# A change to a kernel

A Trainium2 kernel in raw Bass. Each change is traced through the code before it is run; then its result is given, and at the end why.

## The inputs

From the reference program:

~~~python
D_MODEL = 1024
BATCH = 1
SEQ = 256
DEPTH = 2
N_HEADS = 8
HEAD_DIM = 64
QK_WIDTH = 2 * N_HEADS * HEAD_DIM
V_WIDTH = N_HEADS * 2 * HEAD_DIM
Q_BLOCK = 128
ATTN_SCALE = HEAD_DIM ** -0.5
CONV_WIDTH = 31
D_FF = 3584
N_EXPERTS = 8
TOP_K = 2
PLE_DIM = 256
N_EVEN = (DEPTH + 1) // 2
N_ODD = DEPTH // 2
NORM_EPS = 1e-6
LN_EPS = 1e-5
kernel_name = 'hybrid_diffattn_conformer_moe_ple'
~~~

The reference program's inputs, by name, type and shape:

~~~text
x: float32 [1, 256, 1024]
p: float32 [2, 1, 256, 256]
mix_norm_g: float32 [2, 1024]
ffn_norm_g: float32 [2, 1024]
attn_w_qkv: float32 [1, 1024, 3072]
attn_w_o: float32 [1, 1024, 1024]
attn_g_q: float32 [1, 2, 64]
attn_g_k: float32 [1, 2, 64]
attn_lam_q1: float32 [1, 64]
attn_lam_k1: float32 [1, 64]
attn_lam_q2: float32 [1, 64]
attn_lam_k2: float32 [1, 64]
attn_g_sub: float32 [1, 128]
conv_w_pw1: float32 [1, 1024, 2048]
conv_b_pw1: float32 [1, 2048]
conv_w_dw: float32 [1, 31, 1024]
conv_b_dw: float32 [1, 1024]
conv_ln_g: float32 [1, 1024]
conv_ln_b: float32 [1, 1024]
conv_w_pw2: float32 [1, 1024, 1024]
conv_b_pw2: float32 [1, 1024]
ffn_w_gate: float32 [1, 1024, 3584]
ffn_w_up: float32 [1, 1024, 3584]
ffn_w_down: float32 [1, 3584, 1024]
moe_w_router: float32 [1, 1024, 8]
moe_b_router: float32 [1, 8]
moe_w_gate: float32 [1, 8, 1024, 3584]
moe_w_up: float32 [1, 8, 1024, 3584]
moe_w_down: float32 [1, 8, 3584, 1024]
ple_w_proj: float32 [2, 256, 1024]
ple_norm_g: float32 [2, 1024]
ple_gate_norm_g: float32 [2, 1024]
ple_w_gate: float32 [2, 1024, 1024]
~~~

## The kernel

This version passes the check below. Parts that the changes do not touch are left out, as marked.

~~~python
from contextlib import ExitStack
import concourse.bass as bass
from concourse import mybir
F32 = mybir.dt.float32
F32R = mybir.dt.float32r
I32 = mybir.dt.int32
ACT = mybir.ActivationFunctionType
ALU = mybir.AluOpType
AX = mybir.AxisListType.X
P = 128
CW = 512
UNIT = 2 * CW
# ... lines 13 to 15 left out
CG = 32
RING = 14
SPLIT = 4
def program(nc, x, p, mix_norm_g, ffn_norm_g, attn_w_qkv, attn_w_o, attn_g_q, attn_g_k,
# ... lines 20 to 24 left out
    _, S, D = x.shape
    T = S // P
    KT = D // P
    FF = ffn_w_gate.shape[2]
    STEPS = FF // CW
    NE = moe_w_router.shape[2]
# ... lines 31 to 39 left out
    EXTRA = P // 4
# ... lines 41 to 52 left out
    U_FFN = U_WO + 4 * NO
    JOB = 3 * STEPS * 4
    U_PROJ0 = U_FFN + JOB - 4
# ... lines 56 to 65 left out
    with ExitStack() as ctx:
# ... lines 67 to 71 left out
        whi = sb("weight_hi", [P, SPLIT, UNIT], F32R)
        wlo = sb("weight_lo", [P, SPLIT, UNIT], F32R)
# ... lines 74 to 76 left out
        ones = sb("ones", [P, P])
# ... lines 78 to 86 left out
        taps, mask, upper, wr, wr2, lamv, ident4 = overlay(
# ... lines 88 to 93 left out
        pnat1, pTlo1 = overlay(("p_rows_1", [P, T, 2 * P], F32), ("p_T_lo_1", [P, 2, S], F32R))
# ... lines 95 to 97 left out
        ahi, alo = overlay(("act_hi", [P, KT, S], F32R), ("act_lo", [P, KT, S], F32R))
# ... lines 99 to 116 left out
        _, pThi1 = overlay(("before_p_T_hi_1", [P, 2 * T * CW + 4 * P], F32), ("p_T_hi_1", [P, 2, S], F32R))
# ... lines 118 to 123 left out
        emb, _, sgm, gbc, pThi, pTlo = overlay(
# ... lines 125 to 138 left out
        ps = ctx.enter_context(nc.psum_tensor("psum", [P, 8, CW], F32))
# ... lines 140 to 157 left out
        unit_used = sem("unit_used")
# ... lines 159 to 184 left out
        alo_done = sem("alo_done")
# ... lines 186 to 203 left out
        silu_done = sem("silu_done")
# ... lines 205 to 207 left out
        hTlo_done = sem("hTlo_done")
        pT_ready = sem("pT_ready")
        pThi_done = sem("pThi_done")
        pTlo_done = sem("pTlo_done")
# ... lines 212 to 236 left out
        cnt_ready = sem("counts_ready")
# ... lines 238 to 272 left out
        dve_seq = sem("dve_seq")
# ... lines 274 to 295 left out
            def to(self, n):
                while self.next < n:
                    self.one(self.next, self.j)
                    self.next += 1
# ... lines 300 to 308 left out
            def step(self, ins):
                self.wait(self.add(ins))
# ... lines 311 to 320 left out
        def _(sp):
# ... lines 322 to 331 left out
            def feed_forward(first, wg, wu, wd, j=None, proj=None):
                def rows(at, s):
# ... lines 334 to 358 left out
            def expert(first, wg, wu, wd, j=None):
# ... lines 360 to 365 left out
                def rows(s):
# ... lines 367 to 422 left out
        def _(pool):
            pool.memset(ident[:, :], 0.0).then_inc(pool_seq, 1)
            pool.memset(mask[:, :], 0.0).then_inc(pool_seq, 1)
            pool.memset(ones[:, :], 1.0).then_inc(pool_seq, 1)
# ... lines 427 to 435 left out
            for i, src in enumerate((attn_lam_q1, attn_lam_k1, attn_lam_q2, attn_lam_k2)):
                pool.dma_start(lamv[:, i, :], src.broadcast_to([P, HD])).then_inc(late_in, 16)
            pool.dma_start(wr[:, :, :], moe_w_router[0].rearrange("(t p) e -> p t e", p=P)).then_inc(late_in, 16)
            pool.dma_start(rbias[:, :], moe_b_router.broadcast_to([P, NE])).then_inc(late_in, 16)
            def embedding_inputs(i):
# ... lines 441 to 443 left out
                pool.dma_start(gbc[:, :], ple_norm_g[i:i + 1, :].broadcast_to([P, D])).then_inc((p_in, g_in)[i], 16)
# ... lines 445 to 447 left out
            pool.dma_start(cT[:, 0:4, 0:2 * P], conv_b_pw2[0:1, :].rearrange("a (c n) -> a c n", c=4)
                           .broadcast_to([P, 4, 2 * P])).then_inc(b_in, 16)
            pool.wait_ge(alo_done, 24)
            pool.dma_start(ysb[:, :], ffn_norm_g[1:2, :].broadcast_to([P, D])).then_inc(g_in, 16)
# ... lines 452 to 454 left out
        def _(pe):
            def wait_unit(u, j):
                pe.wait_ge(lo_done, after(u + 1, JOB, j))
            def three(dst, ahi_, alo_, bhi_, blo_, first, last, **kw):
                pe.matmul(dst, ahi_, bhi_, start=first, stop=False, **kw)
                pe.matmul(dst, ahi_, blo_, start=False, stop=False, **kw)
                return pe.matmul(dst, alo_, bhi_, start=False, stop=last, **kw)
            def linear_unit(u, i, banks, tiles, j=None, ah=ahi, al=alo):
                wait_unit(u, j)
                s = u % SPLIT
                for k in range(2):
                    kt = 2 * i + k
                    cols = slice(k * CW, (k + 1) * CW)
                    for t in range(tiles):
                        rows = slice(t * P, (t + 1) * P)
                        last = three(ps[:, banks + t, :], ah[:, kt, rows], al[:, kt, rows],
                                     whi[:, s, cols], wlo[:, s, cols], kt == 0, kt == KT - 1)
                last.then_inc(unit_used, 1)
            def linear_tiles(first, banks, j):
                for t in range(T):
                    rows = slice(t * P, (t + 1) * P)
                    for i in range(4):
# ... lines 477 to 479 left out
                        for k in range(2):
                            kt, cols = 2 * i + k, slice(k * CW, (k + 1) * CW)
                            ins = three(ps[:, banks + t, :], ahi[:, kt, rows], alo[:, kt, rows],
                                        whi[:, u % SPLIT, cols], wlo[:, u % SPLIT, cols], kt == 0, kt == KT - 1)
                        if t == T - 1:
                            ins.then_inc(unit_used, 1)
                    if t == 0:
                        ins.then_inc(tile_done, 1)
            def transpose_half(src, half, banks=4):
                for b in range(2):
                    bank = banks + 2 * half + b
# ... lines 491 to 497 left out
            def x_transpose(update, half, banks=4):
                pe.wait_ge(x_half, 2 * (update - 1) + half + 1)
                transpose_half(xres, half, banks)
            def linear(u0, c0, chunks, stage, update=None):
                for c in range(chunks):
                    if c0 + c >= 2:
                        pe.wait_ge(chunk_free, c0 + c - 1)
                    for i in range(4):
                        if c == 0:
                            pe.wait_ge(alo_done, 4 * stage + i + 1)
                        linear_unit(u0 + 4 * c + i, i, 2 * ((c0 + c) % 2), T)
                        if update is not None and c == 1 and i == 1:
                            x_transpose(update, 0)
            def hidden_transpose(n, tiles, i):
                pe.wait_ge(h_done, after(n, STEPS, i))
# ... lines 513 to 517 left out
            def down(u, n, s, tiles, j, i, side=lambda place: None):
                pe.wait_ge(hTlo_done, after(n, STEPS, i))
                for i in range(4):
                    half = i // 2
                    wait_unit(u + i, j)
                    for k in range(2):
                        kt = 2 * (i % 2) + k
                        cols = slice(k * CW, (k + 1) * CW)
                        for t in range(tiles):
                            last = three(ps[:, 4 + 2 * half + t, :], hThi[:, t, kt * P:(kt + 1) * P],
                                         hTlo[:, t, kt * P:(kt + 1) * P], whi[:, (u + i) % SPLIT, cols],
                                         wlo[:, (u + i) % SPLIT, cols], s == 0 and kt == 0,
                                         s == STEPS - 1 and kt == 3)
                    last.then_inc(unit_used, 1)
                    if s == STEPS - 1:
                        side(STEPS + 2 + i)
            def feed_forward(u0, n0, j, job, side, gap=0):
                u = u0
                for s in range(STEPS):
                    n = n0 + s
                    if n:
                        pe.wait_ge(silu_done, after(n, STEPS, job))
                    for i in range(4):
                        if j is None and s == 0:
                            pe.wait_ge(alo_done, 8 + i + 1)
# ... lines 543 to 552 left out
                    if s == 0 and n:
                        pe.wait_ge(hTlo_done, after(n, STEPS, job))
# ... lines 555 to 557 left out
                side(STEPS)
                hidden_transpose(n0 + STEPS, T, job)
                side(STEPS + 1)
                down(u + gap, n0 + STEPS, STEPS - 1, T, j, job, side)
# ... lines 562 to 568 left out
            for c in range(NQKV):
                if c >= 2:
                    pe.wait_ge(chunk_free, c - 1)
                for i in range(4):
                    if c == 0:
                        pe.wait_ge(alo_done, i + 1)
# ... lines 575 to 589 left out
            def scores(h):
# ... lines 591 to 594 left out
                heads = [slice(c * HD, (c + 1) * HD) for c in range(2)]
                b = 2 * (h % 2)
                for c, rows in enumerate(heads):
                    pe.matmul(ps[:, b + c, 0:P], qT[rows, h, 0:P], kT[rows, h, 0:P],
                              start=True, stop=False, skip_group_check=True)
                for c, rows in enumerate(heads):
                    pe.matmul(ps[:, b + c, P:3 * P], qT[rows, h, P:S], kT[rows, h, 0:S],
                              start=False, stop=False, skip_group_check=True)
                for c in range(2):
                    blocks = ps[:, b + c, :].rearrange("p (k n) -> p k n", n=P)[:, 0:4:2, :]
                    last = pe.matmul(blocks, ident_r[:, :], mask_r[:, :].unsqueeze(1).broadcast_to([P, 2, P]),
                                     start=False, stop=True, skip_group_check=True)
                last.then_inc(s_ready, 1)
            def head_out(h):
# ... lines 609 to 611 left out
                b, e = 6 + h % 2, slice(h * P, (h + 1) * P)
# ... lines 613 to 635 left out
                transpose_half(xn, half)
            linear(U_WO, C_WO, NO, 1, update=1)
            def p_transpose(i, bank):
                pe.wait_ge(p_in, 32 + 16 * i)
                for k in range(2):
                    for t in range(T):
# ... lines 642 to 669 stand in the diff
            def gate(u_gate, stage, j, late, banks=4, last=False):
                for c in range(NO):
                    if last and c == NO - 1:
                        linear_tiles(u_gate + 4 * c, banks + 2 * c, j)
                        break
                    for n in range(4):
# ... lines 676 to 682 stand in the diff
            for c in range(4):
                pe.wait_ge(chunk_free, C_PW1 + c - 1)
                for i in range(4):
                    u = U_PW1 + 4 * c + i
                    if c == 0:
                        pe.wait_ge(alo_done, 16 + i + 1)
                    wait_unit(u, None)
                    for k in range(2):
                        kt = 2 * i + k
                        for b in range(4):
                            cols = slice(k * CW + b * P, k * CW + (b + 1) * P)
                            bank, at = 2 * (c % 2) + b // 2, (b % 2) * S
                            last = three(ps[:, bank, at:at + S], whi[:, u % SPLIT, cols],
# ... lines 696 to 702 stand in the diff
                    for t in range(T):
                        last = pe.matmul(ps[:, 4, t * P:(t + 1) * P], ones[:, :],
                                         xn[:, 0, S + t * P:S + (t + 1) * P], start=True, stop=True)
                    last.then_inc(rbc_ready, 1)
            def token_sums(blocks):
                for ch in blocks:
                    pe.wait_ge(convp_done, ch + 1)
                    last = pe.matmul(ps[:, 0, 0:S], ones[:, :], cy[:, ch, :], start=ch == 0, stop=ch == KT - 1)
                return last
            for ch in range(KT):
# ... lines 713 to 716 left out
                for k in range(TAPG):
                    for g in range(4):
                        rows = slice(g * CG, (g + 1) * CG)
                        last = pe.matmul(ps[rows, 4 + ch % 4, 0:S], w4(ch)[:, k, rows],
# ... lines 721 to 723 left out
                    token_sums(range(KT - 2))
            token_sums(range(KT - 2, KT)).then_inc(mean_ready, 1)
            for b in range(KT):
                pe.wait_ge(csq_done, b // 2 + 1)
                last = pe.matmul(ps[:, 3, 0:S], ones[:, :], csq[:, b, :], start=b == 0, stop=b == KT - 1)
# ... lines 729 to 750 stand in the diff
                        for half in range(2):
                            last = pe.matmul(ps[half * LIGHT:(half + 1) * LIGHT, bank, :], sel[:, t, 0:LIGHT],
                                             hrow[:, t, half * CW:(half + 1) * CW], start=t == 0, stop=t == T - 1)
                    last.then_inc(rows_ready, 2)
                else:
# ... lines 756 to 784 left out
            def light_job(j, then_small=True, last_job=False, pair=None):
                first = U_MOE + (2 if last_job else 0)
                halves = [slice(half * LIGHT, (half + 1) * LIGHT) for half in range(2)]
                def step(n):
                    return after(GROUPS + n, GROUPS, j)
# ... lines 790 to 806 left out
                def light_linear(unit, s, bank, middle=None):
                    for i in range(UNITS[s]):
# ... lines 809 to 812 left out
                        if i == 1 and middle is not None:
                            light_transpose(middle)
                        if s == 0 and unit == GATE[0] and i == 3 and pair is not None:
# ... lines 816 to 820 left out
                            pe.sem_inc(unit_used, JOB)
# ... lines 822 to 832 left out
                if last_job:
                    p_transpose(1, 7)
                    pe.wait_ge(sc_done, 4 * j + 4)
                    p_project(U_PROJ1, j, 1, 4)
                elif pair is None:
                    pe.sem_inc(unit_used, JOB)
# ... lines 839 to 864 left out
            def small_job(j):
                def step(n):
                    return after(GROUPS + n, GROUPS, j)
                def wide_unit(u, hi, lo, banks, first, last):
                    wait_unit(u, j)
                    for half in range(2):
                        cols = slice(half * CW, (half + 1) * CW)
                        ins = three(ps[:, banks + half, :], hi, lo, whi[:, u % SPLIT, cols], wlo[:, u % SPLIT, cols],
                                    first, last)
                    ins.then_inc(unit_used, 1)
                def small_linear(unit, s, banks, middle=None):
                    for i in range(UNITS[s]):
                        if s < 3:
                            wide_unit(U_MOE + unit + i, xehi[:, i, :], xelo[:, i, :], banks, i == 0, i == KT - 1)
                        else:
                            linear_unit(U_MOE + unit + i, i, banks, 1, j, xehi, xelo)
                        if middle is not None and i == (3 if s < 3 else 0):
# ... lines 882 to 888 left out
                def small_down(s):
                    pe.wait_ge(ghTlo_done, step(s + 1))
                    for kt in range(UNITS[s]):
# ... lines 892 to 894 left out
                        rows = slice(kt * P, (kt + 1) * P)
                        wide_unit(U_MOE + DOWN[s] + kt, hThi_row[:, rows], hTlo_row[:, rows], 4,
# ... lines 897 to 913 left out
            def big_job(j):
                base = U_MOE + JOB * j
                quarters = [slice(q * EXTRA, (q + 1) * EXTRA) for q in range(NQ)]
                seen = GROUPS * j
                def wide_unit(unit, hi, lo, banks, first, last):
                    pe.wait_ge(big_lo_done, unit + 1)
                    s = (U_MOE + unit) % SPLIT
                    for half in range(2):
                        cols = slice(half * CW, (half + 1) * CW)
                        ins = three(ps[:, banks + half, :], hi, lo, whi[:, s, cols], wlo[:, s, cols], first, last)
                    ins.then_inc(unit_used, 1)
                def narrow_unit(unit, i, bank):
# ... lines 926 to 931 left out
                    ins.then_inc(unit_used, 1)
# ... lines 933 to 984 left out
                def down_section(s):
# ... lines 986 to 988 left out
                    def main(kt):
                        rows = slice(kt * P, (kt + 1) * P)
# ... lines 991 to 1073 left out
        def _(act):
            def split_hi(u, j):
                act.wait_ge(piece_in[(u // 2) % RING],
                            after(16 * (u // 2 // RING + 1), 16 * (JOB // 2 // RING), j))
                if u >= SPLIT:
                    act.wait_ge(unit_used, after(u - SPLIT + 1, JOB, j))
                act.activation(whi[:, u % SPLIT, :], raw(u), ACT.Copy).then_inc(hi_done, 1)
            split = Splitter(split_hi)
            own = Order(act, act_seq)
            rows = [(V_MIX, mix_norm_g, 16), (V_FFN, ffn_norm_g, 16), (V_PLEG, ple_gate_norm_g, 16),
                    (V_BPW1, conv_b_pw1, 16), (V_BDW, conv_b_dw, 8), (V_LNG, conv_ln_g, 8),
                    (V_LNB, conv_ln_b, 8)]
            for at, src, n in rows:
# ... lines 1087 to 1091 left out
            def square_half(r, half):
                act.wait_ge(x_half, 2 * (r - 1) + half + 1)
                cols = slice(half * CW, (half + 1) * CW)
# ... lines 1095 to 1099 left out
            def hi_half(tp, half, gain, banks=4):
                for b in range(2):
                    act.wait_ge(tp_ready, tp + 2 * half + b + 1)
                    for k in range(2):
                        kt = 4 * half + 2 * b + k
                        ins = act.activation(ahi[:, kt, :], ps[:, banks + 2 * half + b, k * S:(k + 1) * S],
# ... lines 1106 to 1126 left out
            for c in range(NQKV):
                q = U_QKV + 4 * c + 3
                pair = ps[:, 2 * (c % 2):2 * (c % 2) + 2, :]
                if c < 4:
                    split.to(q + 4)
                    act.wait_ge(unit_used, q + 1)
# ... lines 1133 to 1139 left out
                else:
                    split.to(q + 4)
                    act.wait_ge(unit_used, q + 1)
# ... lines 1143 to 1146 left out
            act.activation(wr2[:, :, 0:NE], wr[:, :, :], ACT.Copy).then_inc(wr_done, 1)
            act.wait_ge(lam_part, 1)
            act.activation(lamexp, lamsum, ACT.Exp).then_inc(lam_part, 1)
            def exps(h):
# ... lines 1151 to 1153 left out
                for t in range(T):
                    for c in range(2):
                        i = 4 * (h % 3) + 2 * t + c
                        keys = slice(0, P) if t == 0 else slice(P, 3 * P)
# ... lines 1158 to 1185 left out
            def feed_forward(u0, n0, j, job):
                u = u0
                def hidden_hi(n):
                    act.wait_ge(hT_ready, after(n, STEPS, job))
                    act.activation(hThi[:, :, :], ps[:, 2:4, :], ACT.Copy).then_inc(hThi_done, 1)
                for s in range(STEPS):
# ... lines 1192 to 1196 left out
                    act.wait_ge(unit_used, after(u + 4, JOB, j))
                    if n:
                        act.wait_ge(h_done, after(n, STEPS, job))
                    if j is not None:
# ... lines 1201 to 1204 left out
                    ins.then_inc(silu_done, 1)
                    u += 12 if s else 8
                split.to(u + 4)
                hidden_hi(n0 + STEPS)
# ... lines 1209 to 1217 left out
            act.activation(pThi[:, :, :], ps[:, 4, :].rearrange("p (k n) -> p k n", k=2),
# ... lines 1219 to 1222 left out
            def embed_root(i, u_proj, j, banks=0, squares=emb):
                act.wait_ge(unit_used, after(u_proj + 2, JOB, j))
                for t in range(T):
                    ins = act.activation(squares[:, t, :],
                                         ps[:, banks + 2 * t:banks + 2 * t + 2, :].rearrange("p b n -> p (b n)"),
                                         ACT.Square, accum_out=hsq[:, t:t + 1])
                own.step(ins)
                act.activation(hstd[:, 0:2], hsq[:, 0:2], ACT.Sqrt, bias=eps, scale=1.0 / D).then_inc(e_std, 1)
            def gate_sigmoid(i, c, q, j, banks=4):
                by_tile = i == 1 and c == NO - 1
                if c:
                    act.wait_ge(chunk_free, (C_GATE1 if i else C_GATE0) + 1)
                for t in range(T):
                    if by_tile and t == 0:
                        act.wait_ge(tile_done, 1)
                    elif by_tile or t == 0:
# ... lines 1239 to 1255 stand in the diff
            gate_sigmoid(0, 0, q, None)
            split.to(q + 6)
            square_half(3, 0)
            hi_half(16, 0, vec(V_MIX + KT))
            q += 4
# ... lines 1261 to 1288 left out
            shift(act, slice(4, 6), range(2, 4), x4_in[1])
            for ch in range(4):
                conv_out(ch)
            shift(act, slice(6, 8), range(2, 4), x4_in[2])
# ... lines 1293 to 1301 left out
            for b in range(KT):
# ... lines 1303 to 1305 left out
                if b % 2:
                    act.wait_ge(cs_done, b + 1)
                    act.activation(ahi[:, b - 1:b + 1, :], csq[:, b - 1:b + 1, :], ACT.Copy).then_inc(ahi_done, 1)
# ... lines 1309 to 1341 left out
                def step(n):
                    return after(GROUPS + n, GROUPS, j)
# ... lines 1344 to 1372 left out
            def small_job(j):
                def step(n):
                    return after(GROUPS + n, GROUPS, j)
# ... lines 1376 to 1380 left out
                for s in range(GROUPS):
# ... lines 1382 to 1386 left out
                    act.wait_ge(unit_used, after(u + n, JOB, j))
# ... lines 1388 to 1399 left out
                act.wait_ge(unit_used, after(U_MOE + JOB, JOB, j))
# ... lines 1401 to 1403 left out
            def big_job(j):
# ... lines 1405 to 1416 left out
                for s in range(GROUPS):
# ... lines 1418 to 1435 left out
                    act.wait_ge(unit_used, base + GATE[s] + n)
# ... lines 1437 to 1453 left out
                act.wait_ge(unit_used, base + JOB)
# ... lines 1455 to 1486 left out
        def _(dve):
            def split_lo(u, j):
                dve.wait_ge(hi_done, after(u + 1, JOB, j))
                dve.tensor_tensor(wlo[:, u % SPLIT, :], raw(u), whi[:, u % SPLIT, :].bitcast(F32),
                                  ALU.subtract).then_inc(lo_done, 1)
# ... lines 1492 to 1505 left out
            def lo_half(m, half, gain, banks=4):
                for b in range(2):
# ... lines 1508 to 1516 left out
                    ins.then_inc(alo_done, 1)
            def add_half(half, q, banks, r):
                dve.wait_ge(unit_used, q + 1)
                cols = xres[:, :, half * CW:(half + 1) * CW]
                dve.tensor_tensor(cols, cols, ps[:, banks:banks + 2, :], ALU.add).then_inc(x_half, 1)
# ... lines 1522 to 1543 left out
            for c in range(NQKV):
# ... lines 1545 to 1555 left out
                if c < 4:
# ... lines 1557 to 1565 left out
                    for t in range(T):
                        ins = dve.tensor_tensor(
                            xn[:, t, 0:CW].rearrange("p (g n) -> p g n", n=HD),
                            pair[:, t, :].rearrange("p (g n) -> p g n", n=HD),
                            hrstd[:, 8 * t:8 * t + 8].unsqueeze(2).broadcast_to([P, 8, HD]), ALU.mult)
# ... lines 1571 to 1588 left out
            own.step(dve.tensor_tensor(wr2[:, :, NE:2 * NE], wr[:, :, :], wr2[:, :, 0:NE].bitcast(F32), ALU.subtract))
            dve.wait_ge(lam_part, 2)
            own.step(dve.tensor_tensor(neglam, lamexp[:, 1:2], lamexp[:, 0:1], ALU.subtract))
            own.step(dve.tensor_scalar(neglam, neglam, -LAM0, None, ALU.add))
            for h in range(H):
# ... lines 1594 to 1601 left out
                parts = (slice(0, P), slice(P, 3 * P))
# ... lines 1603 to 1616 left out
            for half in range(2):
                for t in range(T):
                    o4 = xn[:, t, half * CW:(half + 1) * CW].rearrange("p (h n) -> p h n", n=P)
                    at = t * H + 4 * half
                    ins = dve.tensor_tensor(o4, o4, hrstd[:, at:at + 4].unsqueeze(2).broadcast_to([P, 4, P]),
# ... lines 1622 to 1639 left out
            def feed_forward(u0, n0, j, job):
                u = u0
                def hidden(n):
                    dve.wait_ge(silu_done, after(n, STEPS, job))
                    if n > 1:
                        dve.wait_ge(hT_ready, after(n - 1, STEPS, job))
                    if j is not None:
# ... lines 1647 to 1652 left out
                def hidden_lo(n):
                    dve.wait_ge(hThi_done, after(n, STEPS, job))
                    dve.tensor_tensor(hTlo[:, :, :], ps[:, 2:4, :], hThi[:, :, :].bitcast(F32),
                                      ALU.subtract).then_inc(hTlo_done, 1)
                for s in range(STEPS):
                    n = n0 + s
                    if s:
                        split.to(u + 3)
                        dve.wait_ge(unit_used, after(u, JOB, j))
# ... lines 1662 to 1666 left out
                dve.wait_ge(unit_used, after(u, JOB, j))
                hidden(n0 + STEPS)
                split.to(u + 4)
                hidden_lo(n0 + STEPS)
                return u
            dve.wait_ge(pThi_done, 1)
            dve.tensor_tensor(pTlo[:, :, :], ps[:, 4, :].rearrange("p (k n) -> p k n", k=2),
                              pThi[:, :, :].bitcast(F32), ALU.subtract).then_inc(pTlo_done, 1)
            root(1)
            feed_forward(U_FFN, 0, None, None)
            def embed_norm(i, banks=0):
                dve.wait_ge(e_std, i + 1)
                own.step(dve.reciprocal(hrstd[:, 0:2], hstd[:, 0:2]))
                if i:
                    dve.wait_ge(g_in, 32)
                for t in range(T):
                    n = own.add(dve.scalar_tensor_tensor(
                        emb[:, t, :], ps[:, banks + 2 * t:banks + 2 * t + 2, :].rearrange("p b n -> p (b n)"),
                        hrstd[:, t:t + 1], gbc[:, :], ALU.mult, ALU.mult))
                own.wait(n)
                dve.sem_inc(e_done, 1)
            def gated_add(i, c, r):
                cols = slice(c * CW, (c + 1) * CW)
# ... lines 1690 to 1694 left out
                    ins = dve.tensor_tensor(xres[:, t, cols], xres[:, t, cols], emb[:, t, cols], ALU.add)
                    if i:
                        ins.then_inc(out_ready, 1)
                    else:
                        n = own.add(ins)
                if not i:
# ... lines 1701 to 1720 stand in the diff
            square_half(3, 0)
            split.to(q + 6)
            lo_half(4, 0, vec(V_MIX + KT))
            q += 4
            split.to(q + 4)
# ... lines 1726 to 1737 left out
            def glu_scale(cc):
                dve.wait_ge(unit_used, U_PW1 + 8 * cc + 8)
                rbc = xn[:, 1:2, S:2 * S].broadcast_to([P, 4, S])
# ... lines 1741 to 1759 left out
            def tap_weights(b):
                if b >= 4:
                    dve.wait_ge(conv4_used, b - 3)
                dve.tensor_tensor(w4(b).rearrange("p k (g n) -> p (k g) n", n=CG),
                                  ident4[:, :].unsqueeze(1).broadcast_to([P, 4 * TAPG, CG]),
                                  taps[:, b * 4 * TAPG:(b + 1) * 4 * TAPG].unsqueeze(2)
                                  .broadcast_to([P, 4 * TAPG, CG]), ALU.mult).then_inc(w4_done, 1)
# ... lines 1767 to 1777 left out
            for b in range(4):
                pair = cy[:, 2 * b:2 * b + 2, :]
                dve.scalar_tensor_tensor(pair, ps[:, 0:1, 0:S].broadcast_to([P, 2, S]), -1.0 / D, pair,
# ... lines 1781 to 1783 left out
            for b in range(4):
                dve.tensor_tensor(cy[:, 2 * b:2 * b + 2, :], cy[:, 2 * b:2 * b + 2, :],
                                  xn[:, 1:2, 0:S].broadcast_to([P, 2, S]), ALU.mult).then_inc(cn_done, 1)
            for b in range(4):
                dve.wait_ge(ahi_done, 20 + b + 1)
                dve.tensor_tensor(alo[:, 2 * b:2 * b + 2, :], csq[:, 2 * b:2 * b + 2, :],
                                  ahi[:, 2 * b:2 * b + 2, :].bitcast(F32), ALU.subtract).then_inc(alo_done, 1)
# ... lines 1791 to 1810 left out
                dve.scalar_tensor_tensor(hrow[:, t, :], xres[:, t, :], rstd[:, t:t + 1], ysb[:, :],
                                         ALU.mult, ALU.mult).then_inc(hf_done, 1)
            m12, g12 = small[:, 128:132], small[:, 132:136]
            pick = small[:, 112:128].rearrange("p (t e) -> p t e", t=T)
            tmp = selT[:, :].rearrange("p (i n) -> p i n", n=16)
            e3 = lambda i: tmp[:, i, :].rearrange("p (t e) -> p t e", t=T)
# ... lines 1817 to 1824 stand in the diff
                    n = own.add(dve.scalar_tensor_tensor(logits[:, t, :], ps[:, 0, at:at + NE], rstd[:, t:t + 1],
                                                         logits[:, t, :] if part else rbias[:, :],
                                                         ALU.mult, ALU.add))
                own.wait(n)
            def top(src, mval, hot):
                own.step(dve.reduce_max(mval, src, AX))
                own.step(dve.tensor_tensor(cand, src, row(mval), ALU.is_equal))
                own.step(dve.tensor_tensor(cand, cand, back, ALU.mult))
                own.step(dve.reduce_max(g12[:, 0:2], cand, AX))
                own.step(dve.tensor_tensor(hot, back, row(g12[:, 0:2]), ALU.is_equal))
# ... lines 1835 to 1839 left out
            dve.tensor_tensor(small[:, 138:140], m12[:, 2:4], m12[:, 0:2], ALU.subtract).then_inc(r_step, 1)
# ... lines 1841 to 1849 left out
            dve.wait_ge(cnt_ready, 1)
            own.step(dve.scalar_tensor_tensor(pos8, ps[:, 1, 0:2 * NE].rearrange("p (t e) -> p t e", t=T), FAR, pick,
# ... lines 1852 to 1857 left out
            def one_hot_gated(col, slots):
                for t in range(T):
                    lanes = iota[:, 0:slots].unsqueeze(1).broadcast_to([P, P // slots, slots])
# ... lines 1861 to 1863 left out
            one_hot(slice(0, 1))
            dve.tensor_copy(jgate[:, :, 0:1], gate8[:, :, 0:1])
            own.step(dve.tensor_scalar(pos8, pos8, -FAR, None, ALU.add))
            one_hot_gated(slice(0, 1), LIGHT)
            def piece(at, n):
                return scratch[:, at:at + n]
            count, key, top8, cap, first64 = (piece(8 * i, NE) for i in range(5))
            size, key16, rank, exist, column, expert16 = (piece(48 + 16 * i, NENT) for i in range(6))
            off16, heavy, late, alone = (piece(160 + 16 * i, NENT) for i in range(4))
            few = piece(224, 8)
            keymax, entries, over, pairs, twice, shift = (few[:, i:i + 1] for i in range(6))
            trow = piece(232, NCOL + 2)
            pos16, gate16 = ([piece(256 + 64 * i + 16 * t, NENT) for t in range(T)] for i in range(2))
            NJ = NCOL - 1
# ... lines 1878 to 1887 stand in the diff
            own.step(dve.tensor_scalar(cap, top8, float(EXTRA), float(P), ALU.mult, ALU.add))
            dve.scalar_tensor_tensor(size[:, 0:NE], top8, -1000.0, count, ALU.mult, ALU.add)
            n = own.add(dve.tensor_tensor(size[:, NE:NENT], count, cap, ALU.subtract))
            dve.tensor_copy(off16[:, 0:NE], first64)
            n = own.add(dve.tensor_tensor(off16[:, NE:NENT], first64, cap, ALU.add))
            own.wait(n)
            dve.scalar_tensor_tensor(key16, size, float(NENT), iota16, ALU.mult, ALU.add)
# ... lines 1895 to 1897 left out
            n = own.add(dve.tensor_tensor(larger, key16.unsqueeze(1).broadcast_to([P, NENT, NENT]),
                                          key16.unsqueeze(2).broadcast_to([P, NENT, NENT]), ALU.is_gt))
# ... lines 1900 to 1907 left out
            dve.tensor_scalar(alone, rank, twice, 0.0, ALU.subtract, ALU.max)
            own.step(dve.tensor_scalar(late, late, shift, None, ALU.mult))
            own.step(dve.tensor_tensor(late, late, alone, ALU.subtract))
# ... lines 1911 to 1913 left out
            own.step(dve.scalar_tensor_tensor(column[:, 0:NE], top8, 2.0, column[:, 0:NE], ALU.mult, ALU.add))
            for t in range(T):
                for part in range(2):
                    cols = slice(part * NE, (part + 1) * NE)
# ... lines 1918 to 1920 left out
            for t in range(T):
                n = own.add(dve.tensor_tensor(pos16[t], pos16[t], off16, ALU.subtract))
            hot = grid(0)
            own.step(dve.tensor_tensor(hot, iota[:, 2:NCOL + 1].unsqueeze(2).broadcast_to([P, NJ, NENT]),
# ... lines 1925 to 1943 left out
            def gather_lo(j):
                for b in range(2):
                    dve.wait_ge(xehi_done, j + (b + 1))
                    dve.tensor_tensor(xelo[:, 4 * b:4 * b + 4, :],
                                      ps[:, 6 + b, :].rearrange("p (k n) -> p k n", k=4),
                                      xehi[:, 4 * b:4 * b + 4, :].bitcast(F32),
                                      ALU.subtract).then_inc(xelo_done, 1)
# ... lines 1951 to 1957 left out
            def scatter_add(j, banks):
                for k in range(4):
                    half, t = (k % 2, k // 2) if banks[0] == 4 else (k // 2, k % 2)
                    dve.wait_ge(sc_ready, 4 * j + k + 1)
                    cols = xres[:, t, half * CW:(half + 1) * CW]
                    dve.tensor_tensor(cols, cols, ps[:, banks[k], :], ALU.add).then_inc(sc_done, 1)
            def light_job(j, following, then_small=True, last_job=False):
                first = U_MOE + (2 if last_job else 0)
                def step(n):
                    return after(GROUPS + n, GROUPS, j)
# ... lines 1968 to 1980 left out
            def small_job(j):
                def step(n):
                    return after(GROUPS + n, GROUPS, j)
                def small_hidden(s):
                    n = UNITS[s] // 4
                    dve.wait_ge(unit_used, after(U_MOE + UP[s] + UNITS[s], JOB, j))
# ... lines 1987 to 1989 left out
                def small_lo(s):
                    n = UNITS[s] // 4
                    dve.wait_ge(ghThi_done, step(s + 1))
                    dve.tensor_tensor(hTlo[:, 0:n, :], ps[:, 2:2 + n, :], hThi[:, 0:n, :].bitcast(F32),
                                      ALU.subtract).then_inc(ghTlo_done, 1)
# ... lines 1995 to 2009 left out
            def split_big(u, j):
                dve.wait_ge(hi_done, U_MOE + JOB * j + u + 1)
                dve.tensor_tensor(wlo[:, (U_MOE + u) % SPLIT, :], raw(U_MOE + u),
                                  whi[:, (U_MOE + u) % SPLIT, :].bitcast(F32), ALU.subtract).then_inc(big_lo_done, 1)
            def big_job(j):
# ... lines 2015 to 2018 left out
                def hidden(s):
                    n = UNITS[s] // 4
                    dve.wait_ge(unit_used, base + UP[s] + UNITS[s])
# ... lines 2022 to 2031 left out
                def hidden_lo(s):
                    n = UNITS[s] // 4
                    dve.wait_ge(ghThi_done, GROUPS + seen + s + 1)
                    dve.tensor_tensor(hTlo[:, 0:n, :], ps[:, 2:2 + n, :], hThi[:, 0:n, :].bitcast(F32),
                                      ALU.subtract).then_inc(ghTlo_done, 1)
                units.to(4)
                scatter_add(0, (4, 5, 3, 2))
                one_hot_gated(slice(1, 2), P)
                for t in range(T):
                    lanes = iota[:, 0:EXTRA].unsqueeze(1).broadcast_to([P, NQ, EXTRA])
# ... lines 2042 to 2044 left out
                for s in range(1, GROUPS):
# ... lines 2046 to 2049 left out
                    if s == 2:
                        next_one_hot(j, slice(2, 3))
# ... lines 2052 to 2058 left out
                for q in range(NQ):
                    rows = slice(q * EXTRA, (q + 1) * EXTRA)
# ... lines 2061 to 2093 left out
            dve.tensor_tensor(pTlo1[:, :, :], ps[:, 7, :].rearrange("p (k n) -> p k n", k=2),
                              pThi1[:, :, :].bitcast(F32), ALU.subtract).then_inc(pTlo_done, 1)
# ... lines 2096 to 2136 left out
~~~

## The check

Each version is built for the chip and then run in the instruction-level simulator with its race detector on. The run must end, and the outputs must be finite and agree with the reference within bounds. A version can fail by a data race, a semaphore race, a deadlock, NaN or inf, wrong values, a read of memory that it has not written, or a refusal by the build. The simulator fills memory that was never written with NaN and refuses most reads of bytes that still belong to an earlier tile. The race detector takes semaphore waits and drains, with what follows from them, as order. Queue order serves between TensorE's matmuls and transposes, except in the row-tile case below; on another engine it does not order a compute instruction's write after an earlier compute instruction's read, whatever the distance. It also counts as data races, when nothing orders them, two engines on one PSUM bank and 32-partition quadrant, reads included; two matmuls from different row tiles of one tiling mode into one bank and quadrant; and two Pool instructions in which different Q7 cores both read or both write the same 16 partitions, the cores being counted from each operand's start partition. A wait on an engine's compute instruction covers its earlier compute instructions. Most reads of SBUF or PSUM bytes last written under another tensor's name are refused, padding included.

## Change 1, to the kernel above

~~~diff
--- before.py
+++ after.py
@@ -642,28 +642,35 @@
                         last = pe.transpose(ps[:, bank, k * S + t * P:k * S + (t + 1) * P],
                                             (pnat, pnat1)[i][:, t, k * P:(k + 1) * P], ident[:, :])
                 last.then_inc(pT_ready, 1)
-            def p_project(u, j, i, banks=0):
+            def p_part(u, j, i, k, t, banks):
+                wait_unit(u + k, j)
+                s = (u + k) % SPLIT
+                for half in range(2):
+                    rows, cols = slice(t * P, (t + 1) * P), slice(half * CW, (half + 1) * CW)
+                    last = three(ps[:, banks + 2 * t + half, :], (pThi, pThi1)[i][:, k, rows],
+                                 (pTlo, pTlo1)[i][:, k, rows],
+                                 whi[:, s, cols], wlo[:, s, cols], k == 0, k == 1)
+                return last
+            def p_project(u, j, i, banks):
                 pe.wait_ge(pTlo_done, i + 1)
                 for k in range(2):
-                    wait_unit(u + k, j)
-                    s = (u + k) % SPLIT
                     for t in range(T):
-                        if j is None and k == 0 and t == 1:
-                            pe.wait_ge(hTlo_done, STEPS)
-                        for half in range(2):
-                            rows, cols = slice(t * P, (t + 1) * P), slice(half * CW, (half + 1) * CW)
-                            last = three(ps[:, banks + 2 * t + half, :], (pThi, pThi1)[i][:, k, rows],
-                                         (pTlo, pTlo1)[i][:, k, rows],
-                                         whi[:, s, cols], wlo[:, s, cols], k == 0, k == 1)
+                        last = p_part(u, j, i, k, t, banks)
                     last.then_inc(unit_used, 1 + i * k * JOB)
             def dense_side(place):
                 if place == -1:
                     x_transpose(1, 1)
                     pe.wait_ge(alo_done, 8 + 2)
                     p_transpose(0, 4)
+                if place == STEPS:
+                    pe.wait_ge(pTlo_done, 1)
+                    pe.wait_ge(silu_done, STEPS)
+                    p_part(U_PROJ0, None, 0, 0, 0, 0)
                 if place == STEPS + 1:
-                    pe.wait_ge(silu_done, STEPS)
-                    p_project(U_PROJ0, None, 0)
+                    p_part(U_PROJ0, None, 0, 1, 0, 0)
+                    pe.wait_ge(hTlo_done, STEPS)
+                    for k in range(2):
+                        p_part(U_PROJ0, None, 0, k, 1, 0).then_inc(unit_used, 1)
                 if place == STEPS + 4:
                     x_transpose(2, 0)
             feed_forward(U_FFN, 0, None, None, dense_side, gap=2)
@@ -676,7 +683,7 @@
                         if c == 0:
                             pe.wait_ge(alo_done, 4 * stage + max(n, 1) + 1)
                         linear_unit(u_gate + 4 * c + n, n, banks + 2 * c, T, j)
-                        if n == 1:
+                        if n == c:
                             late(c)
             gate(U_GATE0, 3, None, lambda c: x_transpose(2 + c, 1 - c))
             pe.wait_ge(e_done, 1)
@@ -696,7 +703,7 @@
                                          wlo[:, u % SPLIT, cols], ahi[:, kt, :], alo[:, kt, :],
                                          kt == 0 and b % 2 == 0, kt == KT - 1, skip_group_check=True)
                     last.then_inc(unit_used, 1)
-                    if c == 0 and i == 1:
+                    if c == 0 and i == 0:
                         x_transpose(3, 1)
                 if c == 0:
                     pe.wait_ge(rdiag_done, 1)
@@ -729,22 +736,23 @@
             last.then_inc(var_ready, 1)
             linear(U_PW2, C_PW2, NO, 5, update=4)
             x_transpose(4, 1)
-            for t in range(T):
-                rows = slice(t * P, (t + 1) * P)
-                for kt in range(KT):
-                    pe.wait_ge(alo_done, 24 + kt // 2 + 1)
+            for kt in range(KT):
+                pe.wait_ge(alo_done, 24 + kt // 2 + 1)
+                for t in range(T):
+                    rows = slice(t * P, (t + 1) * P)
                     for a in (ahi, alo):
                         last = pe.matmul(ps[:, 0, 2 * t * NE:2 * (t + 1) * NE], a[:, kt, rows], wr2[:, kt, :],
-                                         start=kt == 0 and a is ahi, stop=kt == KT - 1 and a is alo)
+                                         start=kt == 0 and t == 0 and a is ahi, stop=kt == KT - 1 and a is alo,
+                                         skip_group_check=True)
             last.then_inc(log_ready, 1)
             pe.wait_ge(rm_done, 1)
             m = small[:, 112:128].rearrange("p (t e) -> p t e", t=T)
-            pe.matmul(ps[:, 1, 0:NE], upper[:, :], m[:, 0, :], start=True, stop=True)
-            pe.matmul(ps[:, 1, NE:2 * NE], ones[:, :], m[:, 0, :], start=True, stop=False)
-            pe.matmul(ps[:, 1, NE:2 * NE], upper[:, :], m[:, 1, :], start=False, stop=True)
-            pe.matmul(ps[:, 1, 2 * NE:3 * NE], ones[:, :], m[:, 0, :], start=True, stop=False)
-            pe.matmul(ps[:, 1, 2 * NE:3 * NE], ones[:, :], m[:, 1, :], start=False,
-                      stop=True).then_inc(cnt_ready, 1)
+            pe.matmul(ps[:, 1, 0:2 * NE], upper[:, :], m, start=True, stop=False, skip_group_check=True)
+            pe.matmul(ps[:, 1, NE:2 * NE], ones[:, :], m[:, 0, :], start=False, stop=True,
+                      skip_group_check=True).then_inc(cnt_ready, 1)
+            for t in range(T):
+                last = pe.matmul(ps[:, 3, 0:NE], ones[:, :], m[:, t, :], start=t == 0, stop=t == T - 1)
+            last.then_inc(cnt_ready, 1)
             def gather_rows(slots, bank):
                 if slots == LIGHT:
                     for t in range(T):
@@ -1239,17 +1247,17 @@
                         act.wait_ge(unit_used, after(q + 1, JOB, j))
                     act.activation(sgm[:, t, :], ps[:, banks + 2 * c + t, :], ACT.Sigmoid,
                                    scale=rstd[:, t:t + 1]).then_inc(sgm_done, 1)
-            split.to(U_PROJ0 + 5)
-            embed_root(0, U_PROJ0, None)
             q = U_GATE0 - 1
             split.to(q + 3)
             square_half(2, 0)
             hi_half(12, 0, vec(V_PLEG))
             split.to(q + 4)
             square_half(2, 1)
-            split.to(q + 6)
+            split.to(q + 5)
             hi_half(12, 1, vec(V_PLEG))
             root(2)
+            embed_root(0, U_PROJ0, None)
+            split.to(q + 6)
             act.wait_ge(rstd_done, 2)
             q = U_GATE0 + 3
             split.to(q + 4)
@@ -1701,20 +1709,19 @@
                     own.wait(n)
                     dve.sem_inc(x_half, 1)
                     dve.wait_ge(x_half, 2 * (r - 1) + c + 1)
-            split.to(U_PROJ0 + 5)
-            embed_norm(0)
             q = U_GATE0 - 1
-            split.to(q + 2)
+            split.to(q + 1)
             add_half(0, q - 2, 4, 2)
             square_half(2, 0)
             split.to(q + 3)
             lo_half(3, 0, vec(V_PLEG))
-            split.to(q + 4)
             add_half(1, q, 6, 2)
             square_half(2, 1)
-            split.to(q + 6)
+            split.to(q + 5)
             lo_half(3, 1, vec(V_PLEG))
             root(2)
+            split.to(q + 6)
+            embed_norm(0)
             q = U_GATE0 + 3
             split.to(q + 4)
             gated_add(0, 0, 3)
@@ -1817,8 +1824,8 @@
             back, oh1, oh2, cand, l2 = e3(0), e3(1), e3(2), e3(3), e3(4)
             row = lambda v: v.unsqueeze(2).broadcast_to([P, T, NE])
             iota8 = iota[:, 0:NE].unsqueeze(1).broadcast_to([P, T, NE])
+            own.step(dve.tensor_scalar(back, iota8, -1.0, float(NE), ALU.mult, ALU.add))
             dve.wait_ge(log_ready, 1)
-            own.step(dve.tensor_scalar(back, iota8, -1.0, float(NE), ALU.mult, ALU.add))
             for part in range(2):
                 for t in range(T):
                     at = (2 * t + part) * NE
@@ -1878,10 +1885,11 @@
             grid = lambda i: piece(512 + i * 256, NJ * NENT).rearrange("p (c e) -> p c e", e=NENT)
             by_entry = lambda v: v.unsqueeze(1).broadcast_to([P, NJ, NENT])
             iota_e, iota16 = iota[:, 0:NE], iota[:, 0:NENT]
+            dve.wait_ge(cnt_ready, 2)
             dve.tensor_scalar(first64, iota_e, 0.0, float(LIGHT), ALU.is_equal, ALU.mult)
             dve.tensor_copy(expert16[:, 0:NE], iota_e)
             own.step(dve.tensor_copy(expert16[:, NE:NENT], iota_e))
-            own.step(dve.tensor_tensor(count, ps[:, 1, 2 * NE:3 * NE], first64, ALU.subtract))
+            own.step(dve.tensor_tensor(count, ps[:, 3, 0:NE], first64, ALU.subtract))
             own.step(dve.scalar_tensor_tensor(key, count, float(NE), iota_e, ALU.mult, ALU.add))
             own.step(dve.reduce_max(keymax, key, AX))
             own.step(dve.tensor_scalar(top8, key, keymax, None, ALU.is_equal))
~~~

### Trace

1. Hunks in order.
 - (a) `p_project` is split into `p_part`. The dense projection runs t=0,k=0 at place STEPS, t=0,k=1 at STEPS+1, then t=1 with both `unit_used` increments. It touches PSUM banks 0-3 and `lo_done`, `pTlo_done`, `silu_done`, `hTlo_done`.
 - (b) `gate`: `late(c)` runs at n == c, so c=0 moves from n=1 to n=0.
 - (c) PW1: `x_transpose(3, 1)` moves from i=1 to i=0.
 - (d) Router logits in bank 0: kt becomes the outer loop, with one start flag.
 - (e) Counts: one 16-column matmul in bank 1, totals moved to bank 3, `cnt_ready` raised twice.
 - (f) ACT and (g) DVE: `embed_root`/`embed_norm` move after `root(2)`, and split targets change.
 - (h) `back` is computed before the `log_ready` wait.
 - (i) `count` reads bank 3 after `cnt_ready` 2.

2. Units in (a). STEPS = 3584/512 = 7, JOB = 84, U_PROJ0 = U_FFN+80 = B. The passing walk `u += 12 if s else 8` reaches U_FFN+8+72 = B. With gap=2 the last down uses B+2..B+5. `add_half(1, q, 6, 2)` waits for q+1 with q = U_GATE0-1, which agrees with U_GATE0 = B+6.

3. Can PE hang at STEPS? It waits for `silu_done` 7 and `lo_done` B+1. DVE waits `unit_used` B, runs `hidden(7)`, then `split.to(u + 4)`. ACT raises silu 7, then runs `split.to(u + 4)`; unit B+3 needs `unit_used` B. None of these needs PE to pass STEPS. Next PE does `hidden_transpose(7)`, ACT `hidden_hi`, DVE `hidden_lo`. At STEPS+1 unit B+1 is among those split before `hidden_lo`, and `hTlo_done` 7 follows. No cycle shows.

4. Banks in (a). t=0 writes banks 0,1. Does `hidden(7)` still read them? `feed_forward` admits the next step's gate after only `silu_done` n, while `hTlo_done` n comes before a later part and `hThi` is read from `ps[:, 2:4, :]`; this fits silu as the last reader of the gate banks. t=1 writes banks 2,3 only after `hTlo_done` 7, when ACT's hi and DVE's lo reads are over.

5. Accumulation in (a). The transposes into banks 2,3 fall between k=0 and k=1 of t=0. The Trainium skill's PSUM page limits a start flag's clearing to the output's own bank, so banks 0,1 keep their bits. For t=1, k=0 starts and k=1 adds. `unit_used` is raised on t=1,k=0 and t=1,k=1, each after t=0 has read the same slot. Slot B%4 is reused by B+4, which needs `unit_used` B+1. The counts match the former ones. `p_project` for i=1 keeps its order and repeats a wait.

6. Split order in (f),(g). q = B+5. DVE `split.to(q + 1)` ends at unit B+5; its hi needs `unit_used` B+2, given at STEPS+1. `add_half(0, q - 2, 4, 2)` needs B+4, after two down units. ACT `split.to(q + 3)` ends at B+7, needing B+4. PE's `x_transpose(2, 0)` at STEPS+4 waits for x_half 3 after consuming B+4. The chain runs forward.

7. (b), c=0. Gate n=0 needs `alo_done` 14 and unit B+6: DVE's `split.to(q + 3)` and `lo_half(3, 0)` supply both. Then `x_transpose(2, 1)` waits x_half 4 from `add_half(1, q, 6, 2)`, which needs `unit_used` B+6, all downs. Its output goes to banks 6,7, already read by that add. ACT `split.to(q + 5)` ends at B+9, needing B+6, before `hi_half(12, 1)`. DVE splits the same units before `lo_half(3, 1)`. n=2 and n=3 then get alo 15 and 16. Unit B+10 needs B+7, already gate unit 0. The final gate's callback and its partners are left out.

8. Late embedding. `embed_root` reads banks 0-3; the gate writes banks 4-7. Does PW1 overwrite banks 0,1 too soon? PE has `pe.wait_ge(e_done, 1)` directly after this gate, and `e_done` comes after `embed_norm` has read all four banks. ACT runs `embed_root` before `split.to(q + 6)`; DVE's split of that unit precedes `embed_norm`. DVE therefore waits for ACT's hi, then `e_std`, both issued without needing DVE's later work. `emb` is complete before `gated_add(0, 0, 3)`.

9. (c). PW1 c=0 writes banks 0,1 and the transposes write banks 6,7. x_half 6 comes from the second gated add. Before it DVE prints `split.to(q + 4)`, ending at U_PW1+2, which needs `unit_used` U_PW1-1. Even U_PW1+4 would need only unit 0, already released. Lines 1726 to 1737 are left out; the printed ones close no cycle.

10. (d). The first matmul kt=0,t=0,ahi clears bank 0's bits and writes columns 0-15. The t=1 group then meets clear bits in columns 16-31 and overwrites, and every later matmul adds. By the last trip, kt=7, both halves hold all 16 products. The columns are disjoint, as the PSUM page of the Trainium skill asks of groups sharing one start. x_half 8 in `x_transpose(4, 1)` orders the earlier add reads.

11. (e). `m` is [P,2,8], giving 16 moving elements to 16 output columns: columns 0-7 hold upper·m0, columns 8-15 upper·m1, then ones·m0 is added without start onto set bits. The values equal the old ones. The output is 2-D and the operand 3-D; the element counts agree, and no printed line shows a refusal.

12. Bank 3 lifetime. Its earlier PW2 contents were read before x_half 8. DVE reads bank 1 after `cnt_ready` 1 while PE writes bank 3: different banks. Both increments are on PE, in order, so waits for 1 and 2 are unambiguous. Could a MoE matmul write bank 3 before `count` reads it? The `gather_lo` call must follow the routing code on DVE, so matmuls needing xelo come later than the read; `scatter_add(0, (4, 5, 3, 2))` is later still. The first gather's bank number is left out, so it stays unproved.

13. (h). `back` lies in `selT`. The preceding norm work depends on the last residual halves, and DVE's `lo_half` depends on the last transposes, covering earlier PE reads. Only the router's operands are still in use, and no printed overlay joins `selT` with them. Its overlay and the `iota` wait are left out.

14. Forecast: no certain fault follows from the printed lines. The riskiest new access is the totals in bank 3, ordered to the reader by `dve.wait_ge(cnt_ready, 2)`, with an unseen gather bank as the remaining doubt. A pass is expected; a data race would be the likeliest failure.

Verdict before the run: it passes the check (chance of passing: 71 in 100).

### Result

The version passed the check. It also gave the right result on a Trainium2 chip.

## Why change 1 passed

A near version failed with a data race:

~~~text
PsumBankConflict: PSUM bank conflict (core 0): DVE READ(psum) and the earlier PE WRITE(psum) both use PSUM bank 1, partitions 0-31, and nothing orders them: the earlier instruction is PE instruction #2588 and engine DVE is only synchronized with PE instructions through #2587.
Prior Instruction I-4086 :  PE Matmult out=[dt.float32@psum_set+528:[[4096, 128], [1, 8]]] in=[dt.float32@small_set+120:[[160, 128], [1, 8]], dt.float32@ones_set:[[128, 128], [1, 128]]] start_tensor_calc=False stop_tensor_calc=True tile_size=(128, 128) tile_position=(0, 0)  update:S[counts_ready]++1
[cut]
~~~

From that version to this one:

~~~diff
--- before.py
+++ after.py
@@ -749,8 +749,9 @@
             m = small[:, 112:128].rearrange("p (t e) -> p t e", t=T)
             pe.matmul(ps[:, 1, 0:2 * NE], upper[:, :], m, start=True, stop=False, skip_group_check=True)
-            pe.matmul(ps[:, 1, NE:3 * NE], ones[:, :], m[:, 0:1, :].broadcast_to([P, T, NE]), start=False, stop=False,
+            pe.matmul(ps[:, 1, NE:2 * NE], ones[:, :], m[:, 0, :], start=False, stop=True,
                       skip_group_check=True).then_inc(cnt_ready, 1)
-            pe.matmul(ps[:, 1, 2 * NE:3 * NE], ones[:, :], m[:, 1, :], start=False, stop=True,
-                      skip_group_check=True).then_inc(cnt_ready, 1)
+            for t in range(T):
+                last = pe.matmul(ps[:, 3, 0:NE], ones[:, :], m[:, t, :], start=t == 0, stop=t == T - 1)
+            last.then_inc(cnt_ready, 1)
             def gather_rows(slots, bank):
                 if slots == LIGHT:
@@ -1889,5 +1890,5 @@
             dve.tensor_copy(expert16[:, 0:NE], iota_e)
             own.step(dve.tensor_copy(expert16[:, NE:NENT], iota_e))
-            own.step(dve.tensor_tensor(count, ps[:, 1, 2 * NE:3 * NE], first64, ALU.subtract))
+            own.step(dve.tensor_tensor(count, ps[:, 3, 0:NE], first64, ALU.subtract))
             own.step(dve.scalar_tensor_tensor(key, count, float(NE), iota_e, ALU.mult, ALU.add))
             own.step(dve.reduce_max(keymax, key, AX))
~~~

The easiest place to break was the early release of the counts. DVE waits for `cnt_ready` 1 and then reads `ps[:, 1, 0:2 * NE]` into `pos8`, while PE goes on to the totals. The deciding rule, stated by the check and by the Trainium skill's PSUM page, is that two engines may not touch one bank and quadrant unordered, even at disjoint columns. The line that keeps it right is `last = pe.matmul(ps[:, 3, 0:NE], ones[:, :], m[:, t, :], start=t == 0, stop=t == T - 1)`: after the first increment PE writes bank 3 instead of bank 1. The reader of the totals is held by `dve.wait_ge(cnt_ready, 2)`.

In the near version the first increment sat on the matmul into `ps[:, 1, NE:3 * NE]`, and another into `ps[:, 1, 2 * NE:3 * NE]` followed. The message's `psum_set+528` is bank 1, column 16 (528 - 512), and `small_set+120` is `m[:, 1, :]`, so PE #2588 is that last matmul. DVE was ordered only through #2587, the first increment. The message as printed, cut after the prior instruction, does not name the DVE instruction; it is likely the `pos8` read of columns 0 to 15. The older kernel was protected by a single `cnt_ready` increment after all its bank 1 matmuls.

The trace in hindsight. The forecast was right. Step 12 decided it: "DVE reads bank 1 after `cnt_ready` 1 while PE writes bank 3: different banks", the exact point on which the near version failed. Step 4 rests partly on left-out lines, although the `silu_done` 7 wait is printed. Steps 7, 9, 12 and 13 say themselves what is left out: the last gate's partners, the lines after the PW1 split, the first gather's bank, and the `selT` overlay with the `iota` wait. The passing run settles those doubts for the checker; the chip run gave the right result.

To carry over. When a change raises a semaphore partway through a series of matmuls so that a reader can start early, check that every later matmul not ordered after that read writes another PSUM bank or quadrant; disjoint columns of the same bank are not enough.
